# A change to a kernel

A Trainium2 kernel in raw Bass. Each change is traced through the code before it is run; then its result is given, and at the end why.

## The inputs

From the reference program:

~~~python
D_MODEL = 1024
BATCH = 1
SEQ = 256
DEPTH = 1
D_MIX = D_MODEL
HG_WIDTH = D_MIX // 2
HG_DK = 128
HG_DV = 128
HG_HEADS = HG_WIDTH // HG_DV
HG_CHUNK = 64
NSA_WIDTH = D_MIX - HG_WIDTH
NSA_DH = 64
NSA_HEADS = NSA_WIDTH // NSA_DH
NSA_KV_HEADS = 2
NSA_GROUP = NSA_HEADS // NSA_KV_HEADS
CMP_LEN = 32
CMP_STRIDE = 16
SLC_LEN = 64
SLC_TOPK = 16
WIN = 512
Q_BLOCK = 128
PLE_DIM = 256
PEER_HEADS = 8
PEER_NKEYS = 128
PEER_N = PEER_NKEYS * PEER_NKEYS
PEER_DKEY = 256
PEER_TOPK = 16
PEER_TOKEN_BLOCK = 128
EPS = 1e-6
KV_WIDTH = NSA_KV_HEADS * NSA_DH
SPLIT_SIZES = (HG_WIDTH, HG_WIDTH, HG_WIDTH, HG_WIDTH, NSA_WIDTH,
               KV_WIDTH, KV_WIDTH, KV_WIDTH, KV_WIDTH, KV_WIDTH, KV_WIDTH, 3 * NSA_HEADS)
SPLIT_POINTS = tuple(int(v) for v in np.cumsum(SPLIT_SIZES)[:-1])
D_IN = int(sum(SPLIT_SIZES))
DEPTH_2 = 2
SB_HEADS = 8
SB_HEAD_DIM = 64
SB_WIDTH = SB_HEADS * SB_HEAD_DIM
RET_HEADS = 4
RET_HEAD_DIM = 128
RET_WIDTH = RET_HEADS * RET_HEAD_DIM
def setup_inputs(seed=0):
    out = dict(first_inputs(seed))
    for name, value in second_inputs(seed + 1).items():
        if name != "x":
            out[name + "_2"] = value
    return out
def setup_inputs(seed=0):
    import zlib
    import numpy as np
    out = dict(_drawn_inputs(seed))
    spreads = {}
    factors = {'hg_lb_logits': 4.315,
     'hg_out_norm': 3.004,
     'nsa_q_norm': 2.741,
     'nsa_k_norm': 2.976,
     'ple_gate_norm': 8.0,
     'sb_q_gain_2': 8.0,
     'sb_k_gain_2': 8.0,
     'ret_out_gain_2': 7.243,
     'gla_b_alpha_2': 3.708,
     'gla_out_gain_2': 7.808,
     'ffn_norm_g_2': 3.412,
     'ffn_conv_b_2': 8.0}
    for name, (base, spread) in spreads.items():
        noise = np.random.default_rng([zlib.crc32(name.encode()), seed]).standard_normal(out[name].shape)
        drawn = base * np.exp(spread * noise) if base else spread * noise
        out[name] = __import__('jax').numpy.asarray(drawn.astype(out[name].dtype))
    for name, factor in factors.items():
        out[name] = (out[name] * factor).astype(out[name].dtype)
    return out
~~~

## The kernel

This version passes the check below. Parts that the changes do not touch are left out, as marked.

~~~python
from contextlib import ExitStack
import numpy as np
import concourse.bass as bass
from concourse import mybir
F32 = mybir.dt.float32
U32 = mybir.dt.uint32
F32R = mybir.dt.float32r
I32 = mybir.dt.int32
ALU = mybir.AluOpType
ACT = mybir.ActivationFunctionType
X = mybir.AxisListType.X
P = 128
T, D = 256, 1024
TT, KD = T // P, D // P
EPS = 1e-6
# ... lines 16 to 21 stand in the diff
CMP_LEN, CMP_STRIDE = 32, 16
NCMP = (T - CMP_LEN) // CMP_STRIDE + 1
PH, NK, TOPK = 8, 128, 16
PAIRS = PH * TOPK
HPAIR = 2
UNITS = PH // HPAIR * TT
UROWS = HPAIR * TOPK
GATHER_SLOTS = 8
# ... lines 30 to 51 left out
C_COLS = {}
_at = 0
for _name, _n in (("ident", P), ("dist", TT * T), ("cbias", TT * NH * NCMP), ("cmask", TT * NCMP),
                  ("cos", TT * 64), ("sin", TT * 64), ("decay", HH * T), ("negstrict", P), ("negones", P),
# ... lines 56 to 61 left out
def shape_constants():
# ... lines 63 to 72 left out
    dc = (t[:, :, None] - cend).astype(np.float64)
# ... lines 74 to 116 left out
PLAN = bank_plan()
ROOTS = ["mix1", "nsa_qk", "hg", "kc", "nsa_o", "peer", "ple", "mix2a", "sbqk", "ret", "ffn2a", "mix2b", "gla", "ffn2b"]
# ... lines 119 to 123 left out
def two_blocks(nc, a, consts, out):
    with ExitStack() as ctx:
        def sb(name, shape, dt=F32):
            return ctx.enter_context(nc.sbuf_tensor(name, shape, dt))
        def sem(name):
            return ctx.enter_context(nc.semaphore(name))
        h = sb("h", [P, TT, D])
        hn = sb("hn", [P, TT, D])
        xT = sb("xT", [P, KD, T])
        with ExitStack() as outside_ffn:
            mixed, proj, arena, k2tok, state, wX = (outside_ffn.enter_context(nc.sbuf_tensor(*t, F32)) for t in (
# ... lines 135 to 158 left out
        std = sb("std", [P, len(ROOTS), 32])
# ... lines 160 to 175 left out
        ps = ctx.enter_context(nc.psum_tensor("ps", [P, 8, 512], F32))
        psf = ps[:].rearrange("p b n -> p (b n)")
        ident = cst[:, slice(*C_COLS["ident"])]
        def cview(name):
            return cst[:, slice(*C_COLS[name])]
        def block(i, n=1):
            return arena[:, i:i + n, :].rearrange("p a n -> p (a n)")
        def grid(ap, b, c):
            return ap.rearrange("p (b c) -> p b c", b=b, c=c)
        def tokens(lo, n, tt=None):
            v = proj[:].rearrange("p (t n) -> p t n", t=TT)
            return v[:, :, lo:lo + n] if tt is None else v[:, tt, lo:lo + n]
        def pair(turn):
            return psf[:, turn * 1024:(turn + 1) * 1024]
        gbc = block(7)
        vblock = state[0:NH * NCMP, 0, 512:1024].rearrange("p (h d) -> p h d", h=NH)
        pc = state[:, 1, 512:512 + TT * NH * NCMP].rearrange("p (t n) -> p t n", t=TT)
        pcT = state[0:NH * NCMP, 2, 512:512 + TT * P].rearrange("p (t n) -> p t n", t=TT)
        p_raw, pT = grid(proj[:, 6144:6656], TT, T), grid(proj[:, 6656:7168], 2, T)
        rows = mixed[:].rearrange("p a n -> p (a n)")
        g_rows, cw_rows, pe_rows = rows[:, 0:P], grid(rows[:, P:3 * P], 2, P), grid(rows[:, 3 * P:5 * P], 2, P)
        first_rows = rows[0:FIRST_ROWS, 5 * P:6 * P]
        w1 = wX[:].rearrange("p (k l m) -> p k l m", k=2, l=CMP_LEN)
        keys_raw, keysT = grid(wX[:, 0:2048], 16, P), grid(wX[:, 2048:4096], 16, P)
        ple = grid(wX[:, 0:2048], TT, D)
# ... lines 201 to 206 stand in the diff
        x_in = [sem(f"x_in{tt}") for tt in range(TT)]
        chunk_loaded = [sem(f"chunk_loaded{i}") for i in range(RING)]
        chunk_done = sem("chunk_done")
        pair_read = [sem("pair_read0"), sem("pair_read1")]
        cols_turned, cols_ready = sem("cols_turned"), sem("cols_ready")
        h_ready, ss_ready, var_ready, std_ready = map(sem, ("h_ready", "ss_ready", "var_ready", "std_ready"))
        src_ready, turn_done, xT_ready = map(sem, ("src_ready", "turn_done", "xT_ready"))
        dve_chain, act_chain, pool_chain = map(sem, ("dve_chain", "act_chain", "pool_chain"))
        lb_in, lb_exp = sem("lb_in"), sem("lb_exp")
        sig_ready = sem("sig_ready")
        cl_forget, cl_log, cl_diff, cl_exp, cl_ready = map(sem, ("cl_forget", "cl_log", "cl_diff", "cl_exp", "cl_ready"))
        cl_a_done, cl_a_ready, cl_k2_turned, cl_k2_ready = map(sem, (
            "cl_a_done", "cl_a_ready", "cl_k2_turned", "cl_k2_ready"))
        cl_add_done, cl_state_ready, cl_o_done, cl_o_read = map(sem, (
            "cl_add_done", "cl_state_ready", "cl_o_done", "cl_o_read"))
        qk_ready, qk_turned, qk_read = map(sem, ("qk_ready", "qk_turned", "qk_read"))
        blk_ready, hid_done, hid_ready, kvc_done, kvc_ready = map(sem, (
            "blk_ready", "hid_done", "hid_ready", "kvc_done", "kvc_ready"))
        kcd_ready, kc_turned, kcT_ready, vb_done, vb_ready = map(sem, (
            "kcd_ready", "kc_turned", "kcT_ready", "vb_done", "vb_ready"))
        cs_done, cs_shift, cs_exp, pc_ready, pc_turned, pcT_ready, oc_done = map(sem, (
            "cs_done", "cs_shift", "cs_exp", "pc_ready", "pc_turned", "pcT_ready", "oc_done"))
        s_done, s_shift, s_exp, p_turned, pT_ready, pv_done, o_read = map(sem, (
            "s_done", "s_shift", "s_exp", "p_turned", "pT_ready", "pv_done", "o_read"))
        keys_turned, keysT_ready, sk_done, sk_read, ple_turned, pleT_ready = map(sem, (
            "keys_turned", "keysT_ready", "sk_done", "sk_read", "ple_turned", "pleT_ready"))
        best_exp, idx_ready, dots_done, gelu_done, weights_ready = map(sem, (
            "best_exp", "idx_ready", "dots_done", "gelu_done", "weights_ready"))
        u_landed, v_landed = ([sem(f"{side}_landed{i}") for i in range(GATHER_SLOTS)] for side in "uv")
        u_used, v_pe_used, v_dve_used, diag_ready, slots_taken, units_taken = map(sem, (
            "u_used", "v_pe_used", "v_dve_used", "diag_ready", "slots_taken", "units_taken"))
        sb_z, sb_l, sb_sp, sb_suf, sb_t, sb_w, sb_wm, sb_o, ret_s, ret_d, ret_o = map(sem, (
# ... lines 239 to 244 stand in the diff
            src = a[name if name in a else name + "_2"]
            weights[name] = src[0].rearrange("(k p) n -> p k n", p=P)
        for layer in range(2):
            weights[f"up{layer}"] = a["ffn_w_up_2"][layer].rearrange("(k p) (u n) -> p k u n", p=P, u=2)
            weights[f"down{layer}"] = a["ffn_w_down_2"][layer].rearrange("(k p) n -> p k n", p=P)
        def unit_scores(u):
            return proj[:, 2048 + 512 * u:2048 + 512 * (u + 1)]
        def chunk_width(name, c):
            return min(512, weights[name].shape[2] - 512 * c)
        def slot(i):
            return ring[:, i % RING, :]
        def product_slot(i):
            name, c = CHUNKS[i]
            n = chunk_width(name, c)
            return slot(i)[:, 0:KD * n].rearrange("p (k n) -> p k n", k=KD)
# ... lines 260 to 266 left out
        def read_out(i, side=None):
            turn_, used = PLAN[i]
            if turn_ is None:
                turn_ = side
            return pair_read[turn_], used[turn_] + 1
        def after(name):
            return {"peer": read_out(CHUNK_AT["w_out"] + 1), "ple": (h_ready, 2),
                    "mix2a": (h_ready, 3), "ffn2a": read_out(CHUNK_AT["even_w_out"] + 1),
                    "mix2b": read_out(CHUNK_AT["down0"] + FCH - 1, 1),
                    "ffn2b": read_out(CHUNK_AT["odd_w_out"] + 1),
                    "end": read_out(CHUNK_AT["down1"] + FCH - 1, 1)}[name]
        blockctx = ctx.enter_context(nc.Block())
        @blockctx.sync
        def _(sp):
            for tt in range(TT):
                sp.dma_start(h[:, tt, :], a["x"][0, tt * P:(tt + 1) * P, :]).then_inc(x_in[tt], 16)
            for i, (name, c) in enumerate(CHUNKS):
                if i >= RING:
                    sp.wait_ge(chunk_done, i - RING + 1)
# ... lines 286 to 294 left out
                else:
                    n = chunk_width(name, c)
                    sp.dma_start(product_slot(i), weights[name][:, :, 512 * c:512 * c + n]).then_inc(chunk_loaded[i % RING], 16)
# ... lines 298 to 301 left out
        def _(pe):
            mm = nc.tensor.matmul
            def turn(name):
                n = TURNS.index(name)
                src = mixed if name.startswith("out") else hn
                pe.wait_ge(src_ready, n + 1)
# ... lines 308 to 314 left out
            def begin(i):
                turn_, used = PLAN[i]
                pe.wait_ge(chunk_loaded[i % RING], 16 * (i // RING + 1))
                for side in (0, 1):
                    if turn_ in (None, side) and used[side]:
                        pe.wait_ge(pair_read[side], used[side])
# ... lines 321 to 334 left out
            def chunked_linear(n, dv, q1, k1, q2, k2, value, add_banks, o_banks):
                pe.wait_ge(cl_ready, n + 1)
                for hd in range(HH):
                    for tt in range(TT):
                        for cc in range(2):
                            at = slice(tt * P + cc * CH, tt * P + cc * CH + CH)
# ... lines 341 to 371 left out
            def head_turns(n, src, count, bank0):
                for j in range(count):
                    for tt in range(TT):
                        last = nc.tensor.transpose(ps[:, bank0 + j // 2, (j % 2) * T + tt * P:(j % 2) * T + (tt + 1) * P],
                                                   src(j, tt), ident)
                    if j % 2:
                        last.then_inc(qk_turned, 1)
            pe.wait_ge(ident_in, 16)
            pe.wait_ge(first_in, 32)
            nc.tensor.transpose(ps[:, 0, 0:FIRST_ROWS], first_rows, ident[0:FIRST_ROWS, 0:FIRST_ROWS]).then_inc(cols_turned, 1)
# ... lines 382 to 384 left out
            for c in range(7):
# ... lines 386 to 397 left out
                last.then_inc(chunk_done, 1)
# ... lines 399 to 409 left out
            for side in (0, 1):
                pe.wait_ge(pair_read[side], PLAN[i0 + 7][1][side])
# ... lines 412 to 414 left out
            pe.wait_ge(qk_ready, 1)
# ... lines 416 to 435 left out
            mm(ps[0:NH * NCMP, 1, T:T + P], cview("sel")[0:NCMP, :], kvc[:, 2:4, :], start=True, stop=True).then_inc(vb_done, 1)
# ... lines 437 to 441 left out
            pe.wait_ge(qk_read, 4)
# ... lines 443 to 498 left out
            def plain_product(name, n):
                i1 = CHUNK_AT[name]
                for c in range(n):
                    begin(i1 + c)
                    by_tokens(i1 + c, 0, 512, 0).then_inc(chunk_done, 1)
# ... lines 504 to 513 left out
            for c in range(PH // HPAIR):
                begin(i1 + c)
                by_features(i1 + c, 2 * HPAIR).then_inc(chunk_done, 1)
                pe.wait_ge(*read_out(i1 + c))
                q_ = grid(proj[:, (c % 2) * 1024:(c % 2 + 1) * 1024], 2 * HPAIR, T)
                for tt in range(TT):
# ... lines 520 to 522 left out
                    for hc in range(2 * HPAIR):
                        last = mm(ps[:, 4 + u % 4, hc * P:(hc + 1) * P], q_[:, hc, tt * P:(tt + 1) * P], keysT[:, 2 * HPAIR * c + hc, :],
                                  start=True, stop=True)
                    last.then_inc(sk_done, 1)
            for side in (0, 1):
                pe.wait_ge(pair_read[side], PLAN[i1 + 4][1][side])
            pe.wait_ge(p_in, 16)
            i1 = CHUNK_AT["ple_proj"]
            begin(i1)
            for tt in range(TT):
                for k in range(2):
                    last = nc.tensor.transpose(ps[:, 0, k * T + tt * P:k * T + (tt + 1) * P], p_raw[:, tt, k * P:(k + 1) * P], ident)
# ... lines 535 to 537 left out
            for tt in range(TT):
                for half_ in range(2):
                    for k in range(2):
                        last = mm(ps[:, 2 * tt + half_, :], pT[:, k, tt * P:(tt + 1) * P], w[:, k, 512 * half_:512 * half_ + 512],
                                  start=(k == 0), stop=(k == 1))
            last.then_inc(chunk_done, 1)
            pe.wait_ge(sk_read, UNITS)
            for u in range(UNITS):
                for b in range(UROWS):
                    if V_ON_PE[b % GATHER_SLOTS]:
# ... lines 548 to 550 left out
                        for half_ in range(2):
                            last = mm(ps[:, 4 + 2 * (u % TT) + half_, :], diags[n % DIAGS], v_slots[b % GATHER_SLOTS][:, 512 * half_:512 * half_ + 512],
                                      start=(u < TT and b == 0), stop=(u >= UNITS - TT and pe_rows_before(u, b + 1) == (u + 1) * PE_PER_UNIT),
                                      skip_group_check=True)
                        last.then_inc(v_pe_used, 1)
            turn("ple")
# ... lines 557 to 610 stand in the diff
                    d_ = block(u % 2)[:, 0:T + P]
                    v_ = [tokens(2560 + u * DK, DK, tt) for tt in range(TT)]
                    mm(ps[:, 4, u * DK:(u + 1) * DK], d_[:, 0:P], v_[0], start=True, stop=True)
                    mm(ps[:, 5, u * DK:(u + 1) * DK], d_[:, P:T], v_[0], start=True, stop=False)
                    mm(ps[:, 5, u * DK:(u + 1) * DK], d_[:, T:T + P], v_[1], start=False, stop=True).then_inc(ret_o, 1)
            turn("out2")
# ... lines 617 to 621 left out
            def conv_ffn(layer):
                turn("ffn2" + "ab"[layer])
                i1 = CHUNK_AT[f"up{layer}"]
                for c in range(FCH):
                    begin(i1 + c)
                    for u in range(2):
                        j = FUNITS * layer + 2 * c + u
                        hi, lo = (w[:].rearrange("p (k n) -> p k n", k=KD) for w in unit_split(j))
                        for f in range(2):
                            o = psf[:, 1024 * PLAN[i1 + c][0] + 512 * u + T * f:][:, 0:T]
                            for step, (w, x_) in enumerate(((hi, x_hi), (lo, x_hi), (hi, x_lo))):
                                if c == u == f == 0 and step == 2:
                                    pe.wait_ge(x_lo_ready, layer + 1)
                                for k in range(KD):
                                    last = mm(o, w[:, k, f * P:(f + 1) * P], x_[:, k, :], start=(step == k == 0), stop=(step == 2 and k == KD - 1))
                        last.then_inc(unit_done if u == 0 else chunk_done, 1)
                i1 = CHUNK_AT[f"down{layer}"]
                for c in range(FCH):
                    begin(i1 + c)
# ... lines 641 to 648 left out
                    last.then_inc(chunk_done, 1)
# ... lines 650 to 652 left out
            for n in range(7):
# ... lines 654 to 660 left out
                last.then_inc(chunk_done, 1)
                if n == 1:
                    pe.wait_ge(small_in, 32)
                    pe.wait_ge(*read_out(i1))
# ... lines 665 to 667 left out
            for side in (0, 1):
                pe.wait_ge(pair_read[side], PLAN[i1 + 7][1][side])
# ... lines 670 to 678 left out
        def _(act):
# ... lines 680 to 691 left out
            def root(name, w, p=P):
                k = ROOTS.index(name)
                act.wait_ge(var_ready, k + 1)
                do(std[0:p, k, 0:w], var[0:p, k, 0:w], ACT.Sqrt).then_inc(std_ready, 1)
# ... lines 696 to 704 left out
            def chunk(i):
                act.wait_ge(chunk_done, i + 1)
                return pair(PLAN[i][0]).rearrange("p (t n) -> p t n", t=TT)
            def copy_tokens(i, col, n=512):
                src = chunk(i)
                do(tokens(col, n), src[:, :, 0:n], ACT.Copy).then_inc(pair_read[PLAN[i][0]], 1)
# ... lines 711 to 722 left out
            def keys_to_tokens(n):
                for tt in range(TT):
                    act.wait_ge(cl_k2_turned, 2 * n + tt + 1)
                    do(k2tok[:, tt, :], ps[:, 5 + tt, :], ACT.Copy).then_inc(cl_k2_ready, 1)
            lo, hi = C_COLS["ident"]
            act.dma_start(cst[:, lo:hi], consts[:, lo:hi]).then_inc(ident_in, 16)
            act.dma_start(first_rows[G_MIX:G_MIX + KD, :], a["mix_norm"][0].rearrange("(r c) -> r c", c=P)).then_inc(first_in, 16)
# ... lines 730 to 737 left out
            act.wait_ge(chunk_done, i0 + 1)
            do(block(0), pair(PLAN[i0][0]), ACT.Sigmoid).then_inc(sig_ready, 1)
            act.wait_ge(chunk_done, i0 + 2)
            do(block(1), pair(PLAN[i0 + 1][0]), ACT.Sigmoid).then_inc(sig_ready, 1)
# ... lines 742 to 747 left out
            do(tokens(HGT, 512), src, ACT.Sigmoid).then_inc(sig_ready, 1)
# ... lines 749 to 751 left out
            do(tokens(NKS, T), src[:, 1, :].rearrange("p (t n) -> p t n", t=TT), ACT.Copy).then_inc(pair_read[PLAN[i0 + 5][0]], 1)
            src = chunk(i0 + 6)
            do(gates[:], src[:, :, T:T + 24], ACT.Sigmoid)
            do(tokens(NKW, T), src[:, :, 0:T], ACT.Copy).then_inc(pair_read[PLAN[i0 + 6][0]], 1)
# ... lines 756 to 758 left out
            for b, g in enumerate((G_NQ, G_NQ, G_KS, G_KW)):
                act.wait_ge(qk_turned, b + 1)
                dst = block(2)[:, 512 * b:512 * b + 512] if b < 2 else block(6)[:, 512 * (b - 2):512 * (b - 1)]
                do(dst, ps[:, 4 + b, :], ACT.Copy, scale=gcol[:, g:g + 1]).then_inc(qk_read, 1)
# ... lines 763 to 777 left out
            for i in range(TT * NH + 2):
                if i >= 2:
# ... lines 780 to 782 left out
                    do(block(3)[:, (u % 2) * 512:][:, 0:512].rearrange("p (a n) -> p a n", a=2)[:, :, 0:nk],
                       ps[:, 6 + u % 2, :].rearrange("p (a n) -> p a n", a=2)[:, :, 0:nk], ACT.Copy).then_inc(pT_ready, 1)
# ... lines 785 to 789 left out
            do(wX[:, 2048:4096], psf[:, 2048:4096], ACT.Copy).then_inc(keysT_ready, 1)
# ... lines 791 to 794 left out
            for c in range(PH // HPAIR):
                act.wait_ge(chunk_done, i1 + c + 1)
                do(proj[:, (c % 2) * 1024:(c % 2 + 1) * 1024], pair(PLAN[i1 + c][0]), ACT.Copy).then_inc(pair_read[PLAN[i1 + c][0]], 1)
                for u in range(TT * c, TT * (c + 1)):
                    act.wait_ge(sk_done, u + 1)
                    do(unit_scores(u), ps[:, 4 + u % 4, :], ACT.Copy).then_inc(sk_read, 1)
            act.wait_ge(ple_turned, 1)
            do(pT.rearrange("p k t -> p (k t)"), ps[:, 0, :], ACT.Copy).then_inc(pleT_ready, 1)
            act.wait_ge(chunk_done, CHUNK_AT["ple_proj"] + 1)
            for side in (0, 1):
                do(ple[:, side, :], pair(side), ACT.Copy).then_inc(pair_read[side], 1)
            def logits_exp(u):
                part = slice(u * UROWS, (u + 1) * UROWS)
# ... lines 808 to 810 left out
            for u in range(UNITS):
                part = slice(u * UROWS, (u + 1) * UROWS)
# ... lines 813 to 817 left out
                for b in range(UROWS):
                    if V_ON_PE[b % GATHER_SLOTS]:
# ... lines 820 to 822 left out
                        do(diags[n % DIAGS], ident, ACT.Copy, scale=gatew[:, u * UROWS + b:u * UROWS + b + 1]).then_inc(diag_ready, 1)
            squares("ple")
            root("ple", TT)
            turn("ple")
            i1 = CHUNK_AT["ple_gate_w"]
            for c in range(2):
                act.wait_ge(chunk_done, i1 + c + 1)
                do(proj[:, c * 1024:(c + 1) * 1024], pair(PLAN[i1 + c][0]), ACT.Sigmoid).then_inc(pair_read[PLAN[i1 + c][0]], 1)
            squares("mix2a")
# ... lines 832 to 851 stand in the diff
                    e = block(4 + i % 2)[:, 0:W]
# ... lines 853 to 860 stand in the diff
                    do(e, e, ACT.Exp, scale=-1.0).then_inc(act_chain, 1)
                    chain += 1
                    act.wait_ge(act_chain, chain)
                    do(e, e, ACT.Ln, bias=1.0).then_inc(sb_l, 1)
                if i >= 1:
                    u = i - 1
                    act.wait_ge(sb_t, u + 1)
# ... lines 868 to 873 stand in the diff
                name = "ffn2" + "ab"[layer]
                squares(name)
                root(name, TT)
                turn(name)
                for c in range(FCH):
                    act.wait_ge(conv_ready, layer * FCH + c + 1)
                    e = conv[:, c % 2]
                    do(e, e, ACT.Silu).then_inc(conv_silu, 1)
# ... lines 882 to 886 left out
            act.wait_ge(chunk_done, i1 + 1)
            do(gaT[:], pair(PLAN[i1][0])[0:16, 0:T], ACT.Copy).then_inc(pair_read[PLAN[i1][0]], 1)
            act.wait_ge(chunk_done, i1 + 2)
            do(block(0), pair(PLAN[i1 + 1][0]), ACT.Copy, scale=DK ** -0.5).then_inc(pair_read[PLAN[i1 + 1][0]], 1)
# ... lines 891 to 899 left out
            act.wait_ge(chunk_done, i1 + 3)
            do(block(2), pair(PLAN[i1 + 2][0]), ACT.Copy).then_inc(pair_read[PLAN[i1 + 2][0]], 1)
            decays(1)
            last_decay(1)
            copy_tokens(i1 + 3, 1024)
            copy_tokens(i1 + 4, 1536)
            for c in (4, 5):
                src = chunk(i1 + c + 1)
                do(tokens(512 * c, 512), src, ACT.Sigmoid).then_inc(sig_ready, 1)
# ... lines 909 to 913 left out
        def _(dve):
            v = nc.vector
            links = [0]
            def link(ins):
                links[0] += 1
                ins.then_inc(dve_chain, 1)
                dve.wait_ge(dve_chain, links[0])
            def rsqrt(name, src, w, p=P, width=None):
                k = ROOTS.index(name)
                v.tensor_scalar(var[0:p, k, 0:w], src, 1.0 / width, EPS, ALU.mult, ALU.add).then_inc(var_ready, 1)
                dve.wait_ge(std_ready, k + 1)
                link(v.reciprocal(rstd[0:p, k, 0:w], std[0:p, k, 0:w]))
                return rstd[0:p, k, 0:w]
            def norm(name, gain=None):
# ... lines 928 to 930 left out
                for tt in range(TT):
                    ins = v.tensor_scalar(hn[:, tt, :], h[:, tt, :], r[:, tt:tt + 1], None, ALU.mult)
                    if tt and gain is None:
                        ins.then_inc(src_ready, 1)
                    elif tt:
                        link(ins)
                if gain is not None:
                    dve.wait_ge(gain_in, 16)
                    v.tensor_tensor(hn[:], hn[:], gain.unsqueeze(1).broadcast_to((P, TT, D)), ALU.mult).then_inc(src_ready, 1)
# ... lines 940 to 948 left out
            def residual(name, n=2):
                i1 = CHUNK_AT[name]
                for c in range(n):
                    dve.wait_ge(chunk_done, i1 + c + 1)
                    o = h[:, :, 512 * c:512 * (c + 1)]
                    v.tensor_tensor(o, o, pair(PLAN[i1 + c][0]).rearrange("p (t n) -> p t n", t=TT), ALU.add)\
                        .then_inc(pair_read[PLAN[i1 + c][0]], 1)
            def over(ap, shape):
                return ap.unsqueeze(len(shape) - 1).broadcast_to(shape)
            def chunk_decays(n):
# ... lines 959 to 964 left out
                else:
                    v.tensor_tensor_scan(block(4), reset[:], block(3), 0.0, ALU.mult, ALU.add).then_inc(cl_diff, 1)
# ... lines 967 to 995 left out
            def heads_rms(name, x, sq, n, w):
                link(v.tensor_tensor(sq, x, x, ALU.mult))
                k = ROOTS.index(name)
                link(v.tensor_reduce(std[:, k, 0:n], grid(sq, n, w), X, ALU.add))
                return rsqrt(name, std[:, k, 0:n], n, width=w)
# ... lines 1001 to 1018 left out
            dve.wait_ge(sig_ready, 1)
            v.scalar_tensor_tensor(block(0), pair(PLAN[i0][0]), DK ** -0.5, block(0), ALU.mult, ALU.mult).then_inc(pair_read[PLAN[i0][0]], 1)
            dve.wait_ge(sig_ready, 2)
            for hd in range(HH):
                f = grid(block(1), HH, T)[:, hd, :]
                ins = v.tensor_scalar(f, f, lbw[:, 5, hd:hd + 1], lbw[:, 0, hd:hd + 1], ALU.mult, ALU.add)
                if hd == 0:
                    ins.then_inc(pair_read[PLAN[i0 + 1][0]], 1)
# ... lines 1027 to 1030 left out
            dve.wait_ge(sig_ready, 3)
            gate = tokens(HGT, 512)
            src = pair(PLAN[i0 + 3][0]).rearrange("p (t n) -> p t n", t=TT)
            v.tensor_tensor(gate, src, gate, ALU.mult).then_inc(pair_read[PLAN[i0 + 3][0]], 1)
# ... lines 1035 to 1043 left out
            dve.wait_ge(*read_out(i0 + 6))
            dve.wait_ge(*read_out(i0 + 5))
            dve.wait_ge(*read_out(i0 + 4))
# ... lines 1047 to 1062 left out
            ins.then_inc(qk_ready, 1)
# ... lines 1064 to 1107 left out
            v.tensor_tensor(pc3, pc3, over(cst8[:, 0, :], (P, TT * NH, NCMP)), ALU.subtract).then_inc(cs_shift, 1)
# ... lines 1109 to 1116 left out
            v.tensor_tensor(pc3, pc3, over(cst8[:, 2, :], (P, TT * NH, NCMP)), ALU.mult).then_inc(pc_ready, 1)
            dve.wait_ge(pc_turned, 1)
            v.tensor_copy(pcT.rearrange("p t n -> p (t n)"), ps[0:NH * NCMP, 1, 0:T]).then_inc(pcT_ready, 1)
            def shift(u):
# ... lines 1121 to 1123 left out
                s_ = grid(block(0, 2)[:, (u % 4) * 512:(u % 4 + 1) * 512], 2, T)[:, :, 0:nk]
                d_ = grid(cview("dist"), TT, T)[:, tt, 0:nk].unsqueeze(1).broadcast_to((P, 2, nk))
                link(v.scalar_tensor_tensor(s_, d_, -SLOPES[hd], grid(ps[:, 4 + u % 2, :], 2, T)[:, :, 0:nk], ALU.mult, ALU.add))
                v.tensor_reduce(nmx[:, u, :], s_, X, ALU.max, negate=True).then_inc(s_shift, 1)
            def combine(tt):
# ... lines 1129 to 1137 left out
                shape = (P, NH, DH)
# ... lines 1139 to 1154 left out
            ins.then_inc(src_ready, 1)
# ... lines 1156 to 1216 left out
            def expert_weights(u):
                w_ = gatew[:, u * UROWS:(u + 1) * UROWS]
# ... lines 1219 to 1225 left out
                v.tensor_tensor(w_, w_, dots[:, u * UROWS:(u + 1) * UROWS], ALU.mult).then_inc(weights_ready, 1)
                dve.wait_ge(weights_ready, u + 1)
            def weighted_row(u, b):
# ... lines 1229 to 1233 left out
                v.scalar_tensor_tensor(o, v_slots[b % GATHER_SLOTS], gatew[:, u * UROWS + b:u * UROWS + b + 1], o,
                                       ALU.mult, ALU.add).then_inc(v_dve_used, 1)
# ... lines 1236 to 1255 left out
            for u in range(UNITS):
# ... lines 1257 to 1276 left out
                if u >= UNITS - TT:
# ... lines 1278 to 1281 left out
                    v.tensor_tensor(h[:, tt, :], h[:, tt, :], psf[:, 2048 + D * tt:2048 + D * (tt + 1)], ALU.add).then_inc(h_ready, 1)
# ... lines 1283 to 1286 left out
            for c in range(2):
                dve.wait_ge(*read_out(i1 + c))
                g_ = grid(proj[:, c * 1024:(c + 1) * 1024], TT, 512)
                link(v.tensor_tensor(g_, g_, ple[:, :, 512 * c:512 * (c + 1)], ALU.mult))
                ins = v.tensor_tensor(h[:, :, 512 * c:512 * (c + 1)], h[:, :, 512 * c:512 * (c + 1)], g_, ALU.add)
# ... lines 1292 to 1295 left out
            dve.wait_ge(*read_out(i1))
            dve.wait_ge(*read_out(i1 + 1))
            k = ROOTS.index("sbqk")
            for tt in range(TT):
                ins = v.tensor_tensor(block(4 + tt), tokens(0, 1024, tt), tokens(0, 1024, tt), ALU.mult)
            link(ins)
            link(v.tensor_reduce(std[:, k, 0:32], grid(block(4, 2), 32, DH), X, ALU.add))
            r = rsqrt("sbqk", std[:, k, 0:32], 32, width=DH)
            for tt in range(TT):
# ... lines 1305 to 1334 stand in the diff
                        dve.wait_ge(sb_w, i - 1)
                    z, l = ps[:, 4 + i % 2, 0:W], block(4 + i % 2)[:, 0:W]
                    lb, sp_ = block(4 + i % 2)[:, W:2 * W], block(6 + i % 2)[:, 0:W]
                    v.scalar_tensor_tensor(lb, z, 0.0, l, ALU.min, ALU.subtract)
                    link(v.scalar_tensor_tensor(sp_, z, 0.0, l, ALU.max, ALU.add))
                    v.tensor_tensor(diagonal(sp_), diagonal(sp_), strict, ALU.mult).then_inc(sb_sp, 1)
                if 1 <= i <= NH:
                    u = i - 1
# ... lines 1343 to 1369 stand in the diff
                i, w = unit_weights(j)
                dve.wait_ge(chunk_loaded[i % RING], 16 * (i // RING + 1))
                if j >= 2:
                    before, k = unit_weights(j - 2)[0], (j - 2) % FUNITS
                    if k < 2 * FCH and k % 2 == 0:
                        dve.wait_ge(unit_done, (j - 2) // FUNITS * FCH + k // 2 + 1)
                    else:
                        dve.wait_ge(chunk_done, before + 1)
                v.tensor_copy(w_hi[j % 2][:], w).then_inc(hi_ready, 1)
                dve.wait_ge(hi_ready, j + 1)
                part = slice(0, FHALF // 2)
                v.tensor_tensor(w_lo[j % 2][:, part], w[:, part], w_hi[j % 2][:, part].bitcast(F32), ALU.subtract).then_inc(lo_ready, 1)
            def conv_ffn(layer):
# ... lines 1383 to 1387 left out
                n, g = TURNS.index(name), TURN_GAIN[name]
                dve.wait_ge(xT_ready, 4 * (n + 1))
                for k in range(KD):
# ... lines 1391 to 1394 left out
                for c in range(FCH):
                    dve.wait_ge(unit_done, layer * FCH + c + 1)
                    split(j + 2 * c + 2)
                    u_, v_ = (grid(pair(PLAN[i1 + c][0])[:, 512 * m:512 * m + 512], 2, T) for m in range(2))
# ... lines 1399 to 1404 left out
                    for back in (1, 2):
                        for f in range(2):
                            ins = v.scalar_tensor_tensor(e[:, f, back:T], u_[:, f, 0:T - back], tap(2 - back, f), e[:, f, back:T], ALU.mult, ALU.add)
# ... lines 1408 to 1410 left out
                    dve.wait_ge(chunk_done, i1 + c + 1)
                    split(j + 2 * c + 3)
                    dve.wait_ge(conv_silu, layer * FCH + c + 1)
                    v.tensor_tensor(e, e, v_, ALU.mult).then_inc(pair_read[PLAN[i1 + c][0]], 1)
                    dve.wait_ge(*read_out(i1 + c))
                    two = slice(2 * c, 2 * c + 2)
# ... lines 1417 to 1420 left out
                dve.wait_ge(chunk_done, CHUNK_AT[f"down{layer}"] + FCH)
                for tt in range(TT):
                    v.tensor_tensor(h[:, tt, :], h[:, tt, :], pair(tt), ALU.add).then_inc(pair_read[tt], 1)
# ... lines 1424 to 1428 left out
            for hd in range(HH):
                ins = v.tensor_scalar(block(1)[:, hd * T:(hd + 1) * T], psf[:, 2048 + T * hd:2048 + T * (hd + 1)],
                                      gcol[:, G_BAL + hd:G_BAL + hd + 1], None, ALU.add)
            ins.then_inc(cl_forget, 1)
            dve.wait_ge(cl_forget, 2)
            v.tensor_scalar(block(6), block(1), 0.0, 1.0 / 16.0, ALU.min, ALU.mult).then_inc(alpha_read, 1)
            dve.wait_ge(alpha_read, 1)
            dve.wait_ge(cl_log, 2)
            link(v.scalar_tensor_tensor(block(3), block(5), -1.0 / 16.0, block(6), ALU.mult, ALU.add))
            chunk_decays(1)
            for c in (4, 5):
                dve.wait_ge(sig_ready, 5 + c - 4)
                g_ = tokens(512 * c, 512)
                src = pair(PLAN[i1 + c + 1][0]).rearrange("p (t n) -> p t n", t=TT)
                v.tensor_tensor(g_, src, g_, ALU.mult).then_inc(pair_read[PLAN[i1 + c + 1][0]], 1)
            chunk_states(1, GLA_DV, [[4, 7], [5, 6], [4, 7]])
            dve.wait_ge(cl_o_done, 4)
            link(v.tensor_copy(block(4, 2), psf[:, 0:2048]))
            r = heads_rms("gla", block(4, 2), block(6, 2), TT * HH, GLA_DV)
            o = grid(block(4, 2), TT * HH, GLA_DV)
            v.tensor_tensor(o, o, over(r, (P, TT * HH, GLA_DV)), ALU.mult).then_inc(cl_o_read, 1)
            dve.wait_ge(cl_o_read, 2)
            v.tensor_tensor(mixed[:], grid(block(4, 2), TT, 1024), tokens(2048, 1024), ALU.mult).then_inc(src_ready, 1)
# ... lines 1452 to 1455 left out
        def _(pool):
# ... lines 1457 to 1465 left out
            for col, n, src in ((G_OUT1, 4, a["hg_out_norm"][0]), (G_OUT1 + 4, 4, a["nsa_out_norm"][0]),
                                (G_PLE, KD, a["ple_gate_norm"][0]), (G_BAL, HH, a["gla_b_alpha_2"][0])):
                lines(col, n, src.rearrange("(r c) -> r c", c=P))
            for col, src in ((G_MIX2[0], a["mix_norm_g_2"]), (G_FFN2[0], a["ffn_norm_g_2"])):
                lines(col, 2 * KD, src.rearrange("l (r c) -> (l r) c", c=P))
# ... lines 1471 to 1483 left out
            for half_ in range(2):
                for kind in range(2):
                    pool.dma_start(w1[DH * half_:DH * half_ + DH, kind], a["cmp_w1"][0, kind].rearrange("(l d) m -> d l m", d=DH)).then_inc(w1_in, 16)
# ... lines 1487 to 1491 left out
            pool.wait_ge(src_ready, 2)
            pool.dma_start(p_raw, a["p"][0, 0].rearrange("(t p) d -> p t d", p=P)).then_inc(p_in, 16)
            def staged(side, u, half_, steps):
                pool.tensor_copy(stage[:, 2 * side + half_, :], routes[:, bass.ds(u * UROWS + half_ * TOPK, TOPK)]).then_inc(pool_chain, 1)
# ... lines 1496 to 1502 left out
            def gather_v(u, b):
                s_ = b % GATHER_SLOTS
# ... lines 1505 to 1509 left out
                pool.indirect_dma_start(v_slots[s_], None, a["peer_v"][0],
                                        bass.IndirectOffsetOnAxis(ap=stage[:, 2 + b // TOPK, b % TOPK:b % TOPK + 1], axis=0))\
                    .then_inc(v_landed[s_], 16)
# ... lines 1513 to 1554 left out
~~~

## The check

Each version is built for the chip and then run in the instruction-level simulator with its race detector on. The run must end, and the outputs must be finite and agree with the reference within bounds. A version can fail by a data race, a semaphore race, a deadlock, NaN or inf, wrong values, a read of memory that it has not written, or a refusal by the build. The simulator fills memory that was never written with NaN and refuses most reads of bytes that still belong to an earlier tile.

## Change 1, to the kernel above

~~~diff
--- before.py
+++ after.py
@@ -16,6 +16,7 @@
 BIG = 1e30
 CH = 64
 NCH = T // CH
+STICK_EVERY = 6
 HH, DK = 4, 128
 HG_DV, GLA_DV = 128, 256
 NH, NG, DH = 8, 2, 64
@@ -201,6 +202,8 @@
         xT_rows = xT[:].rearrange("p (t a) n -> p t (a n)", t=TT)
         v_slots = [mixed[:, 0, :], mixed[:, 1, :], xT_rows[:, 0, :], xT_rows[:, 1, :],
                    wX[:, 2048:3072], wX[:, 3072:4096], proj[:, 0:1024], proj[:, 1024:2048]]
+        rot, rot_sin = (wX[:, 0:2048].rearrange("p (t n) -> p t n", t=TT),
+                        state[:].rearrange("p c n -> p (c n)")[:, 0:2048].rearrange("p (t n) -> p t n", t=TT))
         diags = [state[:, 2, P * j:P * (j + 1)] for j in range(DIAGS)]
         gain_in, ident_in, consts_in, first_in, rows_blank, rows_in, w1_in, small_in, keys_in, p_in = map(sem, (
             "gain_in", "ident_in", "consts_in", "first_in", "rows_blank", "rows_in", "w1_in", "small_in", "keys_in", "p_in"))
@@ -239,6 +242,7 @@
             "sb_z", "sb_l", "sb_sp", "sb_suf", "sb_t", "sb_w", "sb_wm", "sb_o", "ret_s", "ret_d", "ret_o"))
         conv_ready, conv_silu, hidden_ready, x_lo_ready = map(sem, ("conv_ready", "conv_silu", "hidden_ready", "x_lo_ready"))
         hi_ready, lo_ready, lo2_ready, unit_done = map(sem, ("hi_ready", "lo_ready", "lo2_ready", "unit_done"))
+        sb_read, ret_sq = sem("sb_read"), sem("ret_sq")
         ple_sig, alpha_done, alpha_read, out_stored = map(sem, ("ple_sig", "alpha_done", "alpha_read", "out_stored"))
         weights = {}
         for name in ("w_in", "w_out", "peer_wq", "ple_gate_w", "even_w_in", "even_w_out", "odd_w_in", "odd_w_out"):
@@ -557,54 +561,85 @@
             plain_product("ple_gate_w", 2)
             turn("mix2a")
             i1 = CHUNK_AT["even_w_in"]
-            for c in range(7):
+            for c in range(3):
                 begin(i1 + c)
                 by_tokens(i1 + c, 0, 512, 0).then_inc(chunk_done, 1)
             pe.wait_ge(qk_ready, 2)
             head_turns(1, lambda j, tt: tokens(j * P, P, tt), 8, 4)
-            pe.wait_ge(qk_ready, 3)
-            for side in (0, 1):
-                pe.wait_ge(pair_read[side], PLAN[i1 + 7][1][side])
-            rot = block(4, 2).rearrange("p (t n) -> p t n", t=TT)
-            head_turns(2, lambda j, tt: rot[:, tt, j * P:(j + 1) * P], 8, 0)
             sqT, skT = grid(block(0), 4, T), grid(block(1), 4, T)
             rT = grid(block(2, 2), 8, T)
             def sticks(u):
                 at = slice(DH * (u % 2), DH * (u % 2) + DH)
                 mm(ps[:, 4 + u % 2, 0:T], skT[at, u // 2, 0:P], sqT[at, u // 2, :], start=True, stop=True)
                 mm(ps[:, 4 + u % 2, T:T + P], skT[at, u // 2, P:T], sqT[at, u // 2, P:T], start=True, stop=True).then_inc(sb_z, 1)
-            pe.wait_ge(qk_read, 8)
-            sticks(0)
-            sticks(1)
-            for i in range(NH + 2):
+            def suffixes(i):
+                pe.wait_ge(sb_sp, i + 1)
+                if i >= 2:
+                    pe.wait_ge(sb_t, i - 1)
+                sp_ = block(6 + i % 2)[:, 0:T + P]
+                o = ps[:, 6 + i % 2, :]
+                mm(o[:, 0:P], cview("negstrict"), sp_[:, 0:P], start=True, stop=True)
+                mm(o[:, P:T], cview("negstrict"), sp_[:, P:T], start=True, stop=False)
+                mm(o[:, P:T], cview("negones"), sp_[:, T:T + P], start=False, stop=True)
+                mm(o[:, T:T + P], cview("negstrict"), sp_[:, T:T + P], start=True, stop=True).then_inc(sb_suf, 1)
+            def stuck(u):
+                pe.wait_ge(sb_wm, u + 1)
+                if u >= 2:
+                    pe.wait_ge(sb_read, u - 1)
+                w_ = block(6 + u % 2)[:, T + P:2 * (T + P)]
+                v_ = [tokens(1024 + u * DH, DH, tt) for tt in range(TT)]
+                o = ps[:, 6 + u % 2, T + P:512]
+                mm(o[:, 0:DH], w_[:, 0:P], v_[0], start=True, stop=True)
+                mm(o[:, DH:2 * DH], w_[:, P:T], v_[0], start=True, stop=False)
+                mm(o[:, DH:2 * DH], w_[:, T:T + P], v_[1], start=False, stop=True).then_inc(sb_o, 1)
+            def head_step(i):
                 if i < NH:
-                    pe.wait_ge(sb_sp, i + 1)
-                    if i >= 2:
-                        pe.wait_ge(sb_t, i - 1)
-                    sp_ = block(6 + i % 2)[:, 0:T + P]
-                    o = ps[:, 6 + i % 2, :]
-                    mm(o[:, 0:P], cview("negstrict"), sp_[:, 0:P], start=True, stop=True)
-                    mm(o[:, P:T], cview("negstrict"), sp_[:, P:T], start=True, stop=False)
-                    mm(o[:, P:T], cview("negones"), sp_[:, T:T + P], start=False, stop=True)
-                    mm(o[:, T:T + P], cview("negstrict"), sp_[:, T:T + P], start=True, stop=True).then_inc(sb_suf, 1)
+                    suffixes(i)
                 if i + 2 < NH:
                     sticks(i + 2)
                 if i >= 2:
-                    u = i - 2
-                    pe.wait_ge(sb_wm, u + 1)
-                    if u == 0:
-                        pe.wait_ge(qk_read, 12)
-                    w_ = block(6 + u % 2)[:, T + P:2 * (T + P)]
-                    v_ = [tokens(1024 + u * DH, DH, tt) for tt in range(TT)]
-                    mm(ps[:, 0, u * DH:(u + 1) * DH], w_[:, 0:P], v_[0], start=True, stop=True)
-                    mm(ps[:, 1, u * DH:(u + 1) * DH], w_[:, P:T], v_[0], start=True, stop=False)
-                    mm(ps[:, 1, u * DH:(u + 1) * DH], w_[:, T:T + P], v_[1], start=False, stop=True).then_inc(sb_o, 1)
+                    stuck(i - 2)
+            free = 1 - PLAN[i1 + 6][0]
+            def rope_turns(kind):
+                pe.wait_ge(qk_ready, 3 + kind)
+                if kind == 0:
+                    pe.wait_ge(pair_read[free], PLAN[i1 + 7][1][free])
+                else:
+                    pe.wait_ge(qk_read, 9)
+                for j in range(HH):
+                    for tt in range(TT):
+                        last = nc.tensor.transpose(psf[:, 1024 * free + j * T + tt * P:][:, 0:P],
+                                                   rot[:, tt, (HH * kind + j) * P:(HH * kind + j + 1) * P], ident)
+                last.then_inc(qk_turned, 1)
+            n = 0
+            for c in range(3, 7):
+                begin(i1 + c)
+                w = product_slot(i1 + c)
+                for tt in range(TT):
+                    o = psf[:, 1024 * PLAN[i1 + c][0] + 512 * tt:][:, 0:512]
+                    for k in range(KD):
+                        last = mm(o, xT[:, k, tt * P:(tt + 1) * P], w[:, k, :], start=(k == 0), stop=(k == KD - 1))
+                        n += 1
+                        if k == KD - 1 and tt == TT - 1:
+                            last.then_inc(chunk_done, 1)
+                        if n == STICK_EVERY:
+                            pe.wait_ge(qk_read, 8)
+                            sticks(0)
+                            sticks(1)
+                        elif n % STICK_EVERY == 0 and n // STICK_EVERY - 2 < NH + 1:
+                            head_step(n // STICK_EVERY - 2)
+                        if c == 6 and n % 16 in (4, 14):
+                            rope_turns(n % 16 // 8)
+            head_step(NH + 1)
             for i in range(HH + 1):
                 if i < HH:
-                    if i >= 2:
+                    if i < 2:
+                        pe.wait_ge(qk_read, 10)
+                    else:
                         pe.wait_ge(ret_d, i - 1)
-                    mm(ps[:, 2 + i % 2, 0:T], rT[:, 4 + i, 0:P], rT[:, i, :], start=True, stop=True)
-                    mm(ps[:, 2 + i % 2, T:T + P], rT[:, 4 + i, P:T], rT[:, i, P:T], start=True, stop=True).then_inc(ret_s, 1)
+                    o = psf[:, 1024 * free + 512 * (i % 2):][:, 0:T + P]
+                    mm(o[:, 0:T], rT[:, 4 + i, 0:P], rT[:, i, :], start=True, stop=True)
+                    mm(o[:, T:T + P], rT[:, 4 + i, P:T], rT[:, i, P:T], start=True, stop=True).then_inc(ret_s, 1)
                 if i >= 1:
                     u = i - 1
                     pe.wait_ge(ret_d, u + 1)
@@ -832,20 +867,16 @@
             root("mix2a", TT)
             turn("mix2a")
             i1 = CHUNK_AT["even_w_in"]
-            for c in range(6):
+            for c in range(3):
                 copy_tokens(i1 + c, 512 * c)
-                if c == 2:
+                if c == 1:
                     root("sbqk", 32)
-            src = chunk(i1 + 6)
-            do(tokens(3072, 512), src, ACT.Sigmoid).then_inc(sig_ready, 1)
             for b, g in enumerate((G_SBQ, G_SBQ, G_SBK, G_SBK)):
                 act.wait_ge(qk_turned, 4 + b + 1)
                 do(block(b // 2)[:, 512 * (b % 2):512 * (b % 2) + 512], ps[:, 4 + b, :], ACT.Copy,
                    scale=gcol[:, g:g + 1]).then_inc(qk_read, 1)
-            for b in range(4):
-                act.wait_ge(qk_turned, 8 + b + 1)
-                do(block(2, 2)[:, 512 * b:512 * b + 512], ps[:, b, :], ACT.Copy).then_inc(qk_read, 1)
             W = T + P
+            free = 1 - PLAN[i1 + 6][0]
             chain = 0
             for i in range(NH + 1):
                 if i < NH:
@@ -853,8 +884,6 @@
                     act.wait_ge(sb_z, i + 1)
                     if i >= 2:
                         act.wait_ge(sb_sp, i - 1)
-                    if i < 2:
-                        act.wait_ge(qk_turned, 12)
                     do(e, ps[:, 4 + i % 2, 0:W], ACT.Abs).then_inc(act_chain, 1)
                     chain += 1
                     act.wait_ge(act_chain, chain)
@@ -868,6 +897,17 @@
                     if u >= 2:
                         act.wait_ge(sb_o, u - 1)
                     do(block(6 + u % 2)[:, W:2 * W], block(4 + u % 2)[:, W:2 * W], ACT.Exp).then_inc(sb_w, 1)
+                if i in (2, 5, 7):
+                    c = 3 + (2, 5, 7).index(i)
+                    copy_tokens(i1 + c, 512 * c)
+                if i == NH:
+                    for kind in range(2):
+                        act.wait_ge(qk_turned, 8 + kind + 1)
+                        do(block(2 + kind), pair(free), ACT.Copy).then_inc(qk_read, 1)
+            src = chunk(i1 + 6)
+            do(tokens(3072, 512), src, ACT.Silu).then_inc(pair_read[PLAN[i1 + 6][0]], 1)
+            act.wait_ge(ret_o, HH)
+            do(block(5), psf[:, 2048:3072], ACT.Square).then_inc(ret_sq, 1)
             root("ret", TT * HH)
             turn("out2")
             def conv_ffn(layer):
@@ -1305,30 +1345,27 @@
                 q = grid(tokens(0, 1024, tt), 2 * NH, DH)
                 ins = v.tensor_tensor(q, q, over(r[:, tt * 16:(tt + 1) * 16], (P, 2 * NH, DH)), ALU.mult)
             ins.then_inc(qk_ready, 1)
-            dve.wait_ge(*read_out(i1 + 3))
-            dve.wait_ge(*read_out(i1 + 4))
-            shape = (P, 2 * HH, 64)
-            for tt in range(TT):
-                x_ = tokens(1536, 1024, tt).rearrange("p (h e d) -> p h e d", h=2 * HH, e=2)
-                o = block(4 + tt).rearrange("p (h e d) -> p h e d", h=2 * HH, e=2)
+            def rope(tt, kind):
+                dve.wait_ge(*read_out(i1 + 3 + kind))
+                shape = (P, HH, 64)
+                at = slice(HH * kind * P, HH * (kind + 1) * P)
+                x_, o, t_ = (x.rearrange("p (h e d) -> p h e d", h=HH, e=2) for x in (
+                    tokens(1536 + 512 * kind, 512, tt), rot[:, tt, at], rot_sin[:, tt, at]))
                 cos, sin = (grid(cview(n_), TT, 64)[:, tt, :].unsqueeze(1).broadcast_to(shape) for n_ in ("cos", "sin"))
-                t_ = block(6 + tt).rearrange("p (h e d) -> p h e d", h=2 * HH, e=2)
                 v.tensor_tensor(t_[:, :, 0, :], x_[:, :, 1, :], sin, ALU.mult)
                 v.tensor_tensor(t_[:, :, 1, :], x_[:, :, 0, :], sin, ALU.mult)
                 v.tensor_tensor(o[:, :, 0, :], x_[:, :, 0, :], cos, ALU.mult)
                 link(v.tensor_tensor(o[:, :, 1, :], x_[:, :, 1, :], cos, ALU.mult))
                 v.tensor_tensor(o[:, :, 0, :], o[:, :, 0, :], t_[:, :, 0, :], ALU.subtract)
                 ins = v.tensor_tensor(o[:, :, 1, :], o[:, :, 1, :], t_[:, :, 1, :], ALU.add)
-            ins.then_inc(qk_ready, 1)
-            dve.wait_ge(sig_ready, 4)
-            gate = tokens(3072, 512)
-            src = pair(PLAN[i1 + 6][0]).rearrange("p (t n) -> p t n", t=TT)
-            v.tensor_tensor(gate, src, gate, ALU.mult).then_inc(pair_read[PLAN[i1 + 6][0]], 1)
+                if tt == TT - 1:
+                    ins.then_inc(qk_ready, 1)
+            free, gate = 1 - PLAN[i1 + 6][0], tokens(3072, 512)
             W = T + P
             def diagonal(ap):
                 return grid(ap, 3, P)[:, 0:3:2, :]
             strict = cview("sbmask").unsqueeze(1).broadcast_to((P, 2, P))
-            for i in range(NH + 2):
+            for i in range(NH + 3):
                 if i < NH:
                     dve.wait_ge(sb_l, i + 1)
                     if i >= 2:
@@ -1343,27 +1380,34 @@
                     dve.wait_ge(sb_suf, u + 1)
                     lb = block(4 + u % 2)[:, W:2 * W]
                     v.tensor_tensor(lb, lb, ps[:, 6 + u % 2, 0:W], ALU.add).then_inc(sb_t, 1)
-                if i >= 2:
+                if 2 <= i < NH + 2:
                     u = i - 2
                     dve.wait_ge(sb_w, u + 1)
                     w_ = diagonal(block(6 + u % 2)[:, W:2 * W])
                     v.tensor_tensor(w_, w_, strict, ALU.mult).then_inc(sb_wm, 1)
+                if i in (3, 4, 6, 7):
+                    rope(i % 2 if i > 4 else i - 3, i // 5)
+                if i >= 3:
+                    u = i - 3
+                    dve.wait_ge(sb_o, u + 1)
+                    v.tensor_copy(mixed[:, :, u * DH:(u + 1) * DH], grid(ps[:, 6 + u % 2, W:512], TT, DH)).then_inc(sb_read, 1)
             for i in range(HH):
                 dve.wait_ge(ret_s, i + 1)
                 if i >= 2:
                     dve.wait_ge(ret_o, i - 1)
-                if i < 2:
-                    dve.wait_ge(sb_o, NH)
                 dc = grid(cview("decay"), HH, T)[:, i, :]
-                v.tensor_tensor(block(i % 2)[:, 0:T], ps[:, 2 + i % 2, 0:T], dc, ALU.mult)
-                v.tensor_tensor(block(i % 2)[:, T:W], ps[:, 2 + i % 2, T:W], dc[:, 0:P], ALU.mult).then_inc(ret_d, 1)
-            v.tensor_copy(mixed[:, :, 0:512], grid(psf[:, 0:1024], TT, 512))
+                s_ = psf[:, 1024 * free + 512 * (i % 2):][:, 0:W]
+                v.tensor_tensor(block(i % 2)[:, 0:T], s_[:, 0:T], dc, ALU.mult)
+                v.tensor_tensor(block(i % 2)[:, T:W], s_[:, T:W], dc[:, 0:P], ALU.mult).then_inc(ret_d, 1)
+            dve.wait_ge(*read_out(i1 + 6))
             dve.wait_ge(ret_o, HH)
-            link(v.tensor_copy(block(4), psf[:, 2048:3072]))
-            r = heads_rms("ret", block(4), block(5), TT * HH, DK)
-            o = grid(block(4), TT * HH, DK)
-            link(v.tensor_tensor(o, o, over(r, (P, TT * HH, DK)), ALU.mult))
-            v.tensor_tensor(mixed[:, :, 512:1024], grid(block(4), TT, 512), gate, ALU.mult).then_inc(src_ready, 1)
+            link(v.tensor_tensor(grid(block(4), TT, 512), grid(psf[:, 2048:3072], TT, 512), gate, ALU.mult))
+            dve.wait_ge(ret_sq, 1)
+            k = ROOTS.index("ret")
+            link(v.tensor_reduce(std[:, k, 0:TT * HH], grid(block(5), TT * HH, DK), X, ALU.add))
+            r = rsqrt("ret", std[:, k, 0:TT * HH], TT * HH, width=DK)
+            v.tensor_tensor(mixed[:, :, 512:1024].rearrange("p t (h d) -> p t h d", h=HH), block(4).rearrange("p (t h d) -> p t h d", t=TT, h=HH),
+                            grid(r, TT, HH).unsqueeze(3).broadcast_to((P, TT, HH, DK)), ALU.mult).then_inc(src_ready, 1)
             turn("out2")
             residual("even_w_out")
             def split(j):
~~~

### Trace

1. The hunks in order.
- A constant `STICK_EVERY = 6`.
- Views `rot` (wX 0:2048) and `rot_sin` (state 0:2048).
- Semaphores `sb_read`, `ret_sq`.
- PE: projection chunks 3 to 6 are interleaved with head steps. Stick outputs move from banks 0/1 to columns 384:512 of banks 6/7. Rope transposes and retention scores go to the pair `free`.
- ACT: chunk copies 3 to 5 move into the head loop, rope copies come at `i == NH`, the gate becomes one `Silu` incrementing `pair_read` instead of `sig_ready`, and a `Square` fills block(5).
- DVE: `rope` is split into four calls, `sb_read` copies are added, the gate product and its `sig_ready` wait are removed, and the retention norm is rearranged.

2. PE interleave. `n` runs 1 to 64, 16 per chunk. At n=6 come `sticks(0)` and `sticks(1)`; n=12 gives `head_step(0)`, n=36 `head_step(4)`, n=60 `head_step(8)`. The test `n // STICK_EVERY - 2 < NH + 1` admits 8. The trailing `head_step(NH + 1)` is step 9, which runs `stuck(7)`. All 8 heads get suffixes 0..7 and stuck 0..7. For c=6, n is 49..64: n%16==4 is n=52 (kind 0), and 14 is n=62 (14//8=1, kind 1). The counts match.

3. Does the interleave deadlock? Chunk 5 begins after n=32 and needs chunk 3 read, which ACT does after i=2. ACT's exp for u=1 needs `sb_t` 2, so `sb_suf` 2, issued at n=18. Chunk 6 begins after n=48 and needs chunk 4 read after ACT i=5: `sb_t` 5 needs `sb_suf` 5 at n=36, and `sb_o` 3 is `stuck(2)` at n=36. At n=52, chunk 5 must be read after ACT i=7: `sb_z` 8 from n=42, `sb_suf` 7 and `sb_o` 5 from n=48. `qk_ready` 3 comes from DVE i=4. These are all earlier, so no cycle forms here.

4. At n=62 PE waits `qk_ready` 4 (DVE i=7, `rope(1, 1)`) and `qk_read` 9. ACT at i=8 needs `sb_t` 8 (`sb_suf` 8, n=54) and `sb_o` 6 (`stuck(5)`, n=54), then `qk_turned` 9 from n=52. It copies kind 0, giving `qk_read` 9; kind 1 makes `qk_turned` 10 and `qk_read` 10, which retention waits for. `sb_read` for `stuck(5)` is 4, set in DVE i=6 after `sb_o` 4 (n=42). The chain closes with `pe.wait_ge(qk_read, 10)`.

5. New views. `rot` is written by DVE in `rope` before `qk_ready` 3 and 4, and PE reads it after those. `ple` in the same wX columns was last read by DVE in a product under `link`, which DVE has waited for. `rot_sin` is touched by DVE alone here and stops before `state[:, 2, ...]` of `diags`, if a row is 1024 wide; the allocation is left out. The four operations write both `e` halves before the subtract and add read them, with `link` between, so no byte is read unwritten.

6. Do stuck outputs disturb suffix sums in banks 6/7? `start=True` clears bits of the whole bank, but each two-matmul group is issued back to back and no group stays open across another in that bank. Projection groups left open at n=6 sit in banks 0..3, elsewhere. Values survive.

7. Bank order in 6/7. `head_step(i)` issues `suffixes(i)`, then `stuck(i - 2)` in the same bank 6+i%2. DVE in iteration i+1 reads columns 0:384 of that bank after `sb_suf` i+1. It has waited `sb_w` i, which carries only `sb_o` i-2, namely `stuck(i - 3)`. For i=2, `stuck(0)` writes bank 6 with no order against the DVE read of suffix 2. Bytes are disjoint, yet the Trainium skill's PSUM page says two engines in one bank and quadrant at once collide even at disjoint columns. `stuck(0)` is three short matmuls released by `sb_wm` 1, and DVE does two linked passes first, so overlap depends on timing.

8. Retention end. ACT `Square` reads psf 2048:3072 after `ret_o` HH, and DVE multiplies from the same banks 4/5 after the same count. Nothing orders these reads; that page counts ScalarE read against VectorE read as a collision too. This is a second possible conflict, though without a byte hazard. Whether the detector reports it is not shown.

9. Retention data. Scores in `free` follow `qk_read` 10, and reuse is held by `ret_d` i-1. DVE overwrites blocks 0/1 after `ret_s`, which completes after all sticks in PE's program order. Block(5) is written by ACT after its own last `sb_t` wait, and the removed `dve.wait_ge(sb_o, NH)` leaves no gap, since DVE still waits `sb_o` for every head in the stick loop. The gate is applied before the norm scale, while the sum of squares is taken from the ungated PSUM; the product is unchanged.

10. The removed ACT line is `do(tokens(3072, 512), src, ACT.Sigmoid).then_inc(sig_ready, 1)`, and its wait `dve.wait_ge(sig_ready, 4)` went too. Who else counts `sig_ready`? First layer: block(0), block(1) and HGT, totals 1, 2, 3, matched by DVE waits 1, 2, 3. The removed one was 4. The gla layer increments twice in `for c in (4, 5)`: formerly 5 and 6.

11. The gla waits are untouched: `dve.wait_ge(sig_ready, 5 + c - 4)`, so 5 for c=4 and 6 for c=5. After the change the two gla increments give only 4 and 5. `Silu` increments `pair_read`. The wait for 5 passes after the second sigmoid; the wait for 6 has no increment left.

12. Could an unseen line supply a sixth? The passing numbering 1,2,3,4,5,6 pairs each printed increment with one printed wait; the `ple_gate_w` sigmoids increment `pair_read`. No diff line adds one to `sig_ready`. DVE therefore stops before the gla gate product for c=5; `chunk_states(1, ...)` and `src_ready` for the output turn never come, and PE, ACT and the final store wait behind.

13. Ranking: the bank overlaps of steps 7 and 8 occur earlier in the run but are possible rather than certain, with disjoint bytes or two reads. The missing sixth `sig_ready` increment stops every schedule. The forecast is a hang in the gla layer, with a bank conflict report as the alternative.

Verdict before the run: it deadlocks (chance of passing: 3 in 100).

### Result

The version failed with a data race.

~~~text
PsumBankConflict: PSUM bank conflict (core 0): DVE READ(ps) and the earlier PE WRITE(ps) both use PSUM bank 6, partitions 0-31, and nothing orders them: the earlier instruction is PE instruction #1478 and engine DVE is only synchronized with PE instructions through #1473.
Prior Instruction I-2376 :  PE Matmult out=[dt.float32@ps_set+3520:[[4096, 128], [1, 64]]] in=[dt.float32@proj_set+4608:[[7168, 128], [1, 64]], dt.float32@arena_set+6784:[[8192, 128], [1, 128]]] start_tensor_calc=False stop_tensor_calc=True tile_size=(128, 128) tile_position=(0, 0)  update:S[sb_o]++1
Current Instruction I-8373 : DVE TensorTensor wait:S[sb_suf]>=3 out=[dt.float32@arena_set+4480:[[8192, 128], [1, 384]]] in=[dt.float32@arena_set+4480:[[8192, 128], [1, 384]], dt.float32@ps_set+3072:[[4096, 128], [1, 384]]] op=AluOpType.add  update:S[sb_t]++1
~~~

## Trying a fix

Step 7 found this: PE #1478 is the last matmul of `stuck(0)`, and the DVE add waiting `sb_suf` >= 3 reads suffix 2 in bank 6. The add needs a wait on `sb_o`. Steps 8 and 11 name two further faults, mended here through `ret_sq` and `sig_ready`.

~~~diff
--- before.py
+++ after.py
@@ -1379,4 +1379,6 @@
                     u = i - 1
                     dve.wait_ge(sb_suf, u + 1)
+                    if u >= 2:
+                        dve.wait_ge(sb_o, u - 1)
                     lb = block(4 + u % 2)[:, W:2 * W]
                     v.tensor_tensor(lb, lb, ps[:, 6 + u % 2, 0:W], ALU.add).then_inc(sb_t, 1)
@@ -1402,6 +1404,6 @@
             dve.wait_ge(*read_out(i1 + 6))
             dve.wait_ge(ret_o, HH)
+            dve.wait_ge(ret_sq, 1)
             link(v.tensor_tensor(grid(block(4), TT, 512), grid(psf[:, 2048:3072], TT, 512), gate, ALU.mult))
-            dve.wait_ge(ret_sq, 1)
             k = ROOTS.index("ret")
             link(v.tensor_reduce(std[:, k, 0:TT * HH], grid(block(5), TT * HH, DK), X, ALU.add))
@@ -1482,5 +1484,5 @@
             chunk_decays(1)
             for c in (4, 5):
-                dve.wait_ge(sig_ready, 5 + c - 4)
+                dve.wait_ge(sig_ready, 4 + c - 4)
                 g_ = tokens(512 * c, 512)
                 src = pair(PLAN[i1 + c + 1][0]).rearrange("p (t n) -> p t n", t=TT)
~~~

`sb_o` u - 1 marks `stuck(u - 2)`, the last PE write to the bank before the suffix is read. That product needs only `sb_wm` u - 1 and `sb_read` u - 3, both from earlier DVE iterations, so the wait closes no cycle. `ret_sq` separates the two reads of banks 4 and 5, and the gla waits become 4 and 5. The remaining risk is a fault in left-out lines, such as the size of `state` or another count; a pass is likelier. Chance of passing: 86 in 100.

The patched version passed the check.

The run confirms that the three edits together pass; none was tested alone, and the patched version was not run on a chip. The `sb_o` wait cures the reported fault. The forecast's "needs only" is too narrow: `stuck(u - 2)` also waits behind earlier PE work, such as `begin(i1 + 5)` for u=4, though that closes no cycle. The patch gives up two unsafe overlaps. `Square` after the gate product would also serve.

## Why change 1 failed

The deciding rule stands in the Trainium skill's PSUM page: two engines need ordering per bank and quadrant, even at disjoint columns. The old kernel had the same issue order, but its stuck outputs went to banks 0 and 1. On a chip an actual overlap would raise `PSUM_COLLISION` and could return wrong data to DVE; whether these two overlap in time was not run.

The trace in hindsight. Step 7 found the exact pair, and its semaphore numbers hold. Its count of DVE work was off: between `sb_wm` 1 and the add, DVE issues three instructions, of which only the second is linked, not two linked passes. Step 13 went wrong: it called the bank overlaps "possible rather than certain" and put the hang first. The check looks for an ordering, and step 7 had already shown none: `sb_suf` 3 precedes `stuck(0)`, and `sb_w` 2 carries no `sb_o`. The pair also occurs in the stick loop, long before gla, so it is met first. Step 7's remark that overlap "depends on timing" bears on harm to a chip, not on this forecast.

Step 8 named a second conflict, and steps 10 to 12 the missing sixth `sig_ready` increment. By the printed counts the latter would hang DVE, but no run reached either place unmended. The patched version orders the two reads with `ret_sq` and lowers the gla waits to 4 and 5. Its pass agrees with those counts without proving either fault alone.

To carry over. When a change moves one product's output into spare columns of a bank that another engine reads, check that every matmul into the quadrants being read is ordered against the read. Either the reader's wait covers it, or it waits for the read to end. Matmuls issued after the awaited increment count too. A pair shown to be unordered ranks as a certain race for this checker, ahead of a later hang.
